# A change to a kernel

A Trainium2 kernel in raw Bass. Each change is traced through the code before it is run; then its result is given, and at the end why.

## The inputs

From the reference program:

~~~python
D_MODEL = 1024
BATCH = 1
SEQ = 256
DEPTH = 1
CTX_LEN = 256
GRID_W = 64
EPS = 1e-6
HG_HEADS = 4
HG_DK = 128
HG_DV = 128
HG_KDIM = HG_HEADS * HG_DK
HG_WIDTH = HG_HEADS * HG_DV
CHUNK = 32
HY_WIDTH = 512
HY_SHORT = 3
HY_EMB = 33
HY_FILTER_HIDDEN = 64
HY_FILTER_SCALE = 0.05
HY_DECAY_TARGET = 1e-2
HY_FAST_PCT = 0.3
HY_SLOW_PCT = 1.5
SPLIT_POINTS = (HG_KDIM, 2 * HG_KDIM, 3 * HG_KDIM, 3 * HG_KDIM + HG_WIDTH,
                3 * HG_KDIM + 2 * HG_WIDTH, 3 * HG_KDIM + 2 * HG_WIDTH + 3 * HY_WIDTH)
IN_WIDTH = 3 * HG_KDIM + 2 * HG_WIDTH + 3 * HY_WIDTH + 2 * D_MODEL
N_GROUPS = 4
EXPERTS_PER_GROUP = 8
TOP_K = 2
D_EXPERT = 512
F32 = jnp.float32
DEPTH_2 = 2
N_RET_HEADS = 4
RET_HEAD_DIM = 128
N_GLA_HEADS = 4
GLA_KEY_DIM = 64
GLA_VAL_DIM = 128
GLA_GATE_RANK = 16
GLA_GATE_NORM = 16.0
D_FF = 4 * D_MODEL
CHUNK_2 = 64
ROPE_BASE = 10000.0
LN2 = 0.6931471805599453
RET_W = N_RET_HEADS * RET_HEAD_DIM
GLA_K = N_GLA_HEADS * GLA_KEY_DIM
MIX_W = RET_W + GLA_V
def setup_inputs(seed=0):
    out = dict(first_inputs(seed))
    for name, value in second_inputs(seed + 1).items():
        if name != "x":
            out[name + "_2"] = value
    return out
def setup_inputs(seed=0):
    import zlib
    import numpy as np
    out = dict(_drawn_inputs(seed))
    spreads = {}
    factors = {'ctx': 8.0,
     'c_ctx': 8.0,
     'ada_b': 3.046,
     'norm1_g': 3.208,
     'hgrn_lb': 4.907,
     'hgrn_norm_g': 6.71,
     'hy_conv_b': 8.0,
     'hy_filt_b1': 3.816,
     'hy_filt_freq1': 5.273,
     'hy_filt_freq2': 6.138,
     'moe_router_g_b': 28.287,
     'moe_router_e_b': 24.729,
     'norm1_g_2': 4.085,
     'gla_gate_b_2': 3.722,
     'gla_norm_g_2': 8.0,
     'norm2_g_2': 4.344,
     'final_g_2': 2.712,
     'norm2_g': 2.979}
    for name, (base, spread) in spreads.items():
        noise = np.random.default_rng([zlib.crc32(name.encode()), seed]).standard_normal(out[name].shape)
        drawn = base * np.exp(spread * noise) if base else spread * noise
        out[name] = jnp.asarray(drawn.astype(out[name].dtype))
    for name, factor in factors.items():
        out[name] = (out[name] * factor).astype(out[name].dtype)
    return out
~~~

## The kernel

This version passes the check below. Parts that the changes do not touch are left out, as marked.

~~~python
from contextlib import ExitStack
import numpy as np
import concourse.bass as bass
from concourse import mybir
F32 = mybir.dt.float32
F32R = mybir.dt.float32r
BF16 = mybir.dt.bfloat16
I32 = mybir.dt.int32
ALU = mybir.AluOpType
ACT = mybir.ActivationFunctionType
AX = mybir.AxisListType
P = 128
# ... lines 13 to 49 left out
def tables():
# ... lines 51 to 63 left out
    ident = np.eye(P, dtype=f)
# ... lines 65 to 69 left out
    t["base"] = np.ascontiguousarray(np.concatenate([ident, ones, r32f, r32b, fold], axis=1))
# ... lines 71 to 118 left out
def build(nc, T, out):
    ctx = ExitStack()
    with ctx:
# ... lines 122 to 124 left out
        def S(name):
            if name not in sems:
                sems[name] = ctx.enter_context(nc.semaphore(name))
            return sems[name]
        base = sb("base", [P, 2 * P + 2 * L + 16])
# ... lines 130 to 152 left out
        ps = [ctx.enter_context(nc.psum_tensor(f"bank{b}", [P, 512], F32))[:, :] for b in range(8)]
        ident, ones = base[:, 0:P], base[:, P:2 * P]
        fold = base[:, 2 * P + 2 * L:2 * P + 2 * L + 16]
        r32 = [base[:, 2 * P:2 * P + L], base[:, 2 * P + L:2 * P + 2 * L]]
# ... lines 157 to 388 left out
        ROWT = [b2t[:, 2688:2944], b2t[:, 2944:3200]]
        COLT = b2t[:, 3200:3204]
        gmask = A(18564, 256).bitcast(I32).rearrange("p (a b) -> p a b", a=2)
        lgam = A(18820, 24)
        ROT = A3(23968, 4, L)
        def halves(flat):
            return flat.rearrange("p (a b) -> p a b", a=2)
        first_w, second_w = [A3(22944, 2, L), A3(23456, 2, L)], [halves(mrow[0]), halves(RS[:, :])]
        third_w = [[A3(18848, 2, L), A3(19360, 2, L)], [X[:, 0:2, L:2 * L], X[:, 2:4, L:2 * L]]]
        fourth_w = [[A3(19872, 2, L), A3(20384, 2, L)], [X[:, 4:6, L:2 * L], X[:, 6:8, L:2 * L]]]
        WD_RQD = [[first_w, second_w, third_w[l], fourth_w[l]] for l in range(LAYERS)]
        RVD = [A(20896 + 512 * b, 512).rearrange("p (d k v) -> p d k v", d=2, k=2) for b in range(2)]
        RKN = [A3(21920 + 256 * b, 2, P) for b in range(2)]
        RST = [A3(22432 + 256 * b, 2, P) for b in range(2)]
        RSC = [A3(23968 + 512 * b, 2, L) for b in range(3)]
        OQ = A3(2048, 4, 512)
        RMU = et[:, 48:64]
        GT1 = [H[:, 2 * d:2 * d + 2, :] for d in range(2)]
        GLg = [H[:, 4 + 2 * d:6 + 2 * d, :] for d in range(2)]
        GQM, GQD = GT1, GLg
        GKE = [A3(0, 2, 512), A3(4096, 2, 512)]
        GKM = [A3(18848, 2, 512), A3(5120, 2, 512)]
        GKN = [A3(20896, 4, L), A3(19872, 4, L)]
        GST = [A(o, 768).rearrange("p (n t v) -> p n t v", n=3, t=2) for o in (21920, 1024)]
        GSC = [A3(22944, 16, P), A3(2048, 16, P)]
        GEND = [et[:, 32:40], et[:, 40:48]]
        GOQ = A3(4096, 4, 512)
        YTh = AR3(0, 8, 512)
        YTl = [AR3(12288, 4, 512), AR3(22944, 4, 512)]
        WOh = ar_r[:, 18848:22944]
        OUT_BANK = (6, 7, 2, 3, 0, 1, 2, 3)
        def side_of(l, h, side):
            return (2 * h + side, 2 * h + side) if l == 0 else (2 * RT_H + h, h)
        HA = A3(0, 4, 512)
        HAl = AR3(0, 4, 512)
        HAh = AR3(2048, 4, 512)
        Hh = AR3(18848, KT, 512)
        W1h, W2h = ar_r[:, 4096:8192], ar_r[:, 8192:12288]
        NEXTh = [W1h[:, 0:2048], W1h[:, 2048:4096], ar_r[:, 12288:14336], ar_r[:, 22944:24992]]
        MLP_BANK = (4, 5, 2, 3)
        CSIL, CPROD = A3(12288, 2, D), A3(22944, 2, D)
        W1h_cols, W2h_rows = W1h.rearrange("p (k n) -> p k n", k=KT), W2h.rearrange("p (k n) -> p k n", k=4)
        TURNED = (0, 2, 1, 3)
        def blocks_added(call):
            return KT - 4 if call == 5 else KT - 2
        def added_before(call):
            earlier = {0: (), 1: (0,), 4: (0, 1), 5: (0, 1, 4), 6: (0, 1, 4, 5), 7: (0, 1, 4, 5, 6)}[call]
            return sum(blocks_added(c) - 1 for c in earlier)
        AHEAD = 3
        REST = [(k, 0) for k in range(AHEAD)] + [(k, s) for k in range(AHEAD, KT) for s in (1, 0)]
        def mlp_chunks(l, u, m, i):
            per = (4, 2)[l]
            return (MLP0, MLP1)[l] + per * u + (per - 1) * m, i * (32 if l == 0 else 16), i * 2 * per, per
        def phase_end(eng, name, wait=True):
            eng.drain().then_inc(S("phase"), 1)
            if wait:
                eng.wait_ge(S("phase"), 4 * (PHASES.index(name) + 1))
        class NextHigh:
            def __init__(self, j):
                self.parts = [h.rearrange("p (k n) -> p k n", k=4) for h in NEXTh[2 * j:2 * j + 2]]
            def __getitem__(self, at):
                rows_, k, c = at
                return self.parts[k // 4][rows_, k % 4, c]
        @block.tensor
        def _(pe):
            pend = [0]
            tiles = [0]
            def mm(o, l, r, start=True, stop=True, inc=None):
                ins = nc.tensor.matmul(o, l, r, start=start, stop=stop, skip_group_check=True)
                if inc is not None:
                    ins.then_inc(S(inc), 1)
                elif pend[0]:
                    ins.then_inc(used, pend[0])
                    pend[0] = 0
                return ins
            def mm3(o, w, x, start, stop, inc=None):
                mm(o, w[0], x[0], start, False)
                mm(o, w[0], x[1], False, False)
                mm(o, w[1], x[0], False, stop, inc)
            def tr(o, i, inc=None):
                ins = nc.tensor.transpose(o, i, ident)
                if inc is not None:
                    ins.then_inc(S(inc), 1)
            def keep_busy(bank, n):
                for _ in range(n):
                    mm(ps[bank], ident, base[:, 0:512])
            def flush():
                if pend[0]:
                    pe.drain().then_inc(used, pend[0])
                    pend[0] = 0
            def chunk_in(n, turns=0):
                pe.wait_ge(full[n % RING], arrived(n) + turns)
            def chunk_used(slots=1):
                flush()
                pend[0] = slots
            def tile_bank(nb=4):
                t = tiles[0]
                tiles[0] += 1
                if t >= 4:
                    pe.wait_ge(S("tile_free"), t - 3)
                return ps[(t + 1) % 4]
            def stat(call, k, n=2 * L, src=None, bank=6):
                pe.wait_ge(S("squares"), 8 * call + k + 1)
                mm(ps[bank][:, 0:n], ones, (H if src is None else src)[:, k, 0:n], k == 0, k == KT - 1, "sum_ready" if k == KT - 1 else None)
            def sums(call, n, bank=6):
                m = blocks_added(call)
                pe.wait_ge(S("squares_added"), added_before(call) + m - 1)
                for k in (0, *range(m, KT)):
                    if k:
                        pe.wait_ge(S("squares"), 8 * call + k + 1)
                    mm(ps[bank][:, 0:n], ones, H[:, k, 0:n], k == 0, k == KT - 1, "sum_ready" if k == KT - 1 else None)
            def ada(n, g, bank, v=0, V=1, ncols=512, turns=0, blk=1, release=True):
                o = ps[bank]
                chunk_in(n, turns)
                if v == 0:
                    pe.wait_ge(S("ada_out"), g + 1)
                for k in range(KT):
                    q, w = 32 * (k % 4), 14 + 16 * k - 2 * v
                    mm(o[q:q + 32, 0:ncols], silc[blk][:, w:w + 32], as_cols(n, ncols)[:, k, :], v == 0 and k < 4, v == V - 1 and k >= 4,
                       inc="ada_rows" if v == V - 1 and k == KT - 1 else None)
                if release:
                    chunk_used()
            def ada_turn(g, bank, row, V=1, ncols=512):
                pe.wait_ge(S("ada_rows_out"), g + 1)
                m = ncols // P
                for t in range(m):
                    mm(ps[bank][:, 2 * V * t:2 * V * (t + 1)], mrow[row][:, t * P:(t + 1) * P], fold[:, 0:2 * V],
                       inc="ada_turned" if t == m - 1 else None)
            def filters(d):
                for tb in range(2):
                    mm(ps[1 + tb], f_h2[0:64, tb * P:(tb + 1) * P], f_w3[0:64, d * 512:(d + 1) * 512], inc="filt_mm" if tb else None)
            def spectrum(d):
                pe.wait_ge(S("filt_dec"), d + 1)
                for ft in range(4):
                    o = ps[(0, 3, 5, 4)[ft]]
                    for tb in range(2):
                        tab = f_fw if d == 0 else f_tab.rearrange("p (a b) -> p a b", a=2)
                        mm(o, tab[:, tb, ft * P:(ft + 1) * P], f_nats[d][:, tb, :], d == 0 and tb == 0, d == 1 and tb == 1,
                           inc="filt_mm" if d and tb else None)
            pe.wait_ge(S("filter_in"), 16 * 4)
            mm(ps[0][0:64, 0:L], f_w1[0:33, :], f_z[0:33, :], inc="filt_mm")
            pe.wait_ge(S("filt_sin"), 1)
            mm(ps[0][0:64, L:2 * L], f_w2[0:64, :], f_h1[0:64, :], inc="filt_mm")
            pe.wait_ge(S("silu_c"), 1)
            ada(0, 0, 6, blk=0)
            flush()
            pe.wait_ge(S("filt_sin"), 2)
            filters(0)
            pe.wait_ge(S("base_in"), 16)
            ada_turn(0, 6, 0)
            pe.wait_ge(S("filt_dec"), 1)
            filters(1)
            spectrum(0)
            ada(1, 1, 7, blk=0)
            flush()
            ada_turn(1, 7, 1)
            sums(0, 2 * L, 1)
            ada(2, 2, 6, blk=0)
            flush()
            ada(3, 3, 7, blk=0)
            flush()
            ada_turn(2, 6, 0)
            ada_turn(3, 7, 1)
            spectrum(1)
            phase_end(pe, "filters", False)
            for j, c in enumerate(WIN_ORDER[:8]):
                n = win(j)
                def turn_rows(t):
                    if (j, t) == (5, 1):
# ... lines 558 to 757 left out
            keep_busy(7, 2)
# ... lines 759 to 780 left out
            def gather(buf, bank, inc):
                for k in range(KT):
                    for part in range(3):
                        for tb in range(TB):
                            mm(ps[bank][:, k * CAP:(k + 1) * CAP], HB[:, part, tb, k * P:(k + 1) * P], SGv[:, buf, tb, :],
# ... lines 786 to 896 left out
            for l, first, mlp in ((0, L0, MLP0), (1, L1, MLP1)):
# ... lines 898 to 961 left out
                        mm(ps[6 + side][:, sblk * L:(sblk + 1) * L], RK[:, h, side * L + sblk * P:side * L + (sblk + 1) * P],
                           RQ[:, h, side * L:(side + 1) * L], inc="r_scores" if sblk else None)
                def variance(h, bank):
                    pe.wait_ge(S("r_sq"), 4 * l + h + 1)
                    mm(ps[bank][:, 0:W], ones, OQ[:, h, 0:W], inc="r_var")
                keys_turned(0)
                for side in sides:
                    scores(0, side)
                for d in range(2):
                    for t in range(2):
                        mm(ps[(5, 1, 2, 3)[2 * d + t]], GUP[0:32, d, t * P:(t + 1) * P], DT[0:32, :], inc="gate_mm")
                for h in range(RT_H):
                    b = h % 2
                    c = l * RT_H + h
                    pe.wait_ge(S("rk_out"), c + 1)
                    pe.wait_ge(S("r_prep"), c + 1)
                    for d in range(2):
                        for tb in range(2):
                            mm(ps[4][:, L + d * P:L + (d + 1) * P], RKN[b][:, tb, :], RVD[b][:, d, tb, :], tb == 0, tb == 1,
                               "r_state" if (d, tb) == (1, 1) else None)
                    if h:
                        pe.wait_ge(S("gate_out"), 4 * l + h + 1)
                    for side in sides:
                        q, i = side_of(l, h, side)
                        pe.wait_ge(S("r_decayed"), q + 1)
                        if h < RT_H - 1:
                            scores(h + 1, side)
                        for sblk in range(2):
                            mm(ps[h][:, side * L:(side + 1) * L], RV[:, side * 2 + sblk, h * P:(h + 1) * P], RSC[i % 3][:, sblk, :],
                               (side, sblk) == (0, 0), sblk == 1 and side == 1, inc="r_intra" if sblk else None)
                    pe.wait_ge(S("r_state_out"), c + 1)
                    for d in range(2):
                        mm(ps[h][:, 0:L], RST[b][:, d, :], WD_RQD[l][h][1][:, d, :], False, d == 1, inc="r_head" if d else None)
                    if h < RT_H - 1:
                        keys_turned(h + 1)
                    if h:
                        pe.wait_ge(S("r_inverse" if h > 1 else "gate_out"), 4 * l + (h - 1 if h > 1 else 1))
                        variance(h - 1, 5)
                nx = 4 if l == 0 else 2
                order = ([2, 3, 0, 1], [3, 2, 1, 0])
                TB_, SB_ = (6, 4), (4, 6)
                def g_keys(d):
                    pe.wait_ge(S("gke_ready"), 2 * l + d + 1)
                    for ch in range(4):
                        for t in range(2):
                            tr(ps[TB_[d] + ch // 2][:, (ch % 2) * L + t * P:(ch % 2) * L + (t + 1) * P], GKE[d][:, t, ch * P:(ch + 1) * P],
                               "gk_turned" if (ch, t) in ((1, 1), (3, 1)) else None)
                def half_of(part):
                    return range(2 * part, min(nx, 2 * part + 2))
                def g_scores(d, part):
                    g = 2 * l + d
                    pe.wait_ge(S("gq_ready"), 2 * g + 1)
                    if part and nx == 4:
                        pe.wait_ge(S("g_masked"), (0, 8, 16, 20)[g] + 4)
                    for ch in half_of(part):
                        for h in range(4):
                            r = slice(64 * (h % 2), 64 * (h % 2) + 64)
                            k = ch * 2 + h // 2
                            mm(ps[SB_[d] + h % 2][:, (k % 4) * P:(k % 4 + 1) * P], GKM[d][r, h // 2, ch * P:(ch + 1) * P],
                               GQM[d][r, h // 2, ch * P:(ch + 1) * P], inc="g_scores" if h == 3 else None)
                def g_updates(d):
                    pe.wait_ge(S("gk_out"), 2 * (2 * l + d + 1))
                    for n, ch in enumerate(order[d][:3]):
                        for h in range(4):
                            r = slice(64 * (h % 2), 64 * (h % 2) + 64)
                            mm(ps[TB_[d] + n // 2][r, (n % 2) * L + (h // 2) * P:(n % 2) * L + (h // 2 + 1) * P],
                               GKN[d][:, ch, h * 64:(h + 1) * 64], GV[:, ch, h * P:(h + 1) * P], inc="g_update" if h == 3 else None)
                def g_intra(d, part):
                    pe.wait_ge(S("g_masked"), (0, 8, 16, 20)[2 * l + d] + (8 if part and nx == 4 else 4))
                    for ch in half_of(part):
                        for h in range(4):
                            mm(ps[h][:, ch * P:(ch + 1) * P], GV[:, ch, h * P:(h + 1) * P], GSC[d][:, (h % 2) * 8 + ch * 2 + h // 2, :], (d, ch) == (0, 0), False)
                def g_inter(d):
                    for n, ch in enumerate(order[d]):
                        if n == 0 or ch >= nx:
                            continue
                        pe.wait_ge(S("g_state"), 3 * (2 * l + d) + n)
                        for h in range(4):
                            r = slice(64 * (h % 2), 64 * (h % 2) + 64)
                            mm(ps[h][:, ch * P:(ch + 1) * P], GST[d][r, n - 1, h // 2, :], GQD[d][r, h // 2, ch * P:(ch + 1) * P], False, (d, n) == (1, 3),
# ... lines 1042 to 1055 stand in the diff
                g_scores(1, 0)
                g_updates(1)
                g_scores(1, 1)
                g_intra(1, 0)
                g_intra(1, 1)
                pe.wait_ge(S("gq_ready"), 4 * l + 4)
                g_inter(1)
                w_out = as_cols(first + 16)
                woh, wol = WOh.rearrange("p (k n) -> p k n", k=KT), as_cols(first + 17, slot=low)
                def out_tile(t, ks):
                    c = slice((t % 4) * P, (t % 4 + 1) * P)
                    for k in ks:
                        done = "w_out_mm" if k == KT - 1 else None
                        if t < 4:
                            mm(ps[OUT_BANK[t]][:, 0:W], w_out[:, k, c], YT[:, k, 0:W], k == 0, k == KT - 1, done)
                        else:
                            mm3(ps[OUT_BANK[t]][:, 0:W], (woh[:, k, c], wol[:, k, c]), (YTh[:, k, 0:W], YTl[k // 4][:, k % 4, 0:W]),
                                k == 0, k == KT - 1, done)
                def g_sum(h):
                    pe.wait_ge(S("g_sq"), 4 * l + h + 1)
                    if h >= 2:
                        pe.wait_ge(S("g_inverse"), 4 * l + h - 1)
                    mm(ps[4 + h % 2][:, 0:W], ones, GOQ[:, h, 0:W], inc="g_sum")
                g_sum(0)
                g_sum(1)
                chunk_in(first + 16)
                out_tile(0, (0, 1))
                g_sum(2)
                out_tile(0, (2, 3))
                g_sum(3)
                phase_end(pe, f"l{l}_att", False)
                out_tile(1, (0, 1, 2, 3))
                for k in range(4, KT):
                    pe.wait_ge(S("y_ready"), 10 * l + k + 1)
                    for t in range(2):
                        out_tile(t, (k,))
                for t in range(2, KT):
                    if t == 4:
                        pe.wait_ge(S("y_ready"), 10 * l + KT + 2)
                    if t >= 6:
                        pe.wait_ge(S("w_out_added"), 8 * l + t - 3)
                    out_tile(t, range(KT))
                    if t % 4 == 3:
                        chunk_used()
                sums(ncall, W)
                ncall += 1
                phase_end(pe, f"l{l}_out", wait=False)
                if l:
                    keep_busy(7, 2)
                pe.wait_ge(S("phase"), 4 * (PHASES.index(f"l{l}_out") + 1))
                def mlp_pair(i):
                    n = mlp
                    turns = i * (32 if l == 0 else 16)
                    for u in range(2):
                        j = i * 2 + u
                        opening = (i, u) == (0, 0)
                        def hid(nt, k):
                            c = slice(nt * P, (nt + 1) * P)
                            mm3(ps[nt][:, 0:W], (W1h_cols[:, k, c], as_cols(n, slot=low)[:, k, c]), (Hh[:, k, 0:W], Hl[:, k, 0:W]),
                                k == 0, k == KT - 1, "hid_mm" if k == KT - 1 else None)
                        early = opening and l == 0
                        if early:
                            for a in range(2):
                                ada(n + 1 + a, 7, 7, a, 2, ADA_COLS, release=False)
                        if opening or l == 0:
                            pe.wait_ge(S("w1_split"), 16 * l + 2 * j + 2)
                        if opening:
                            w1 = (W1h_cols, as_cols(n, slot=low))
                            for k in range(KT):
                                pe.wait_ge(S("normed"), 40 + 32 * l + (2 - l) * (k + 1))
                                for nt in range(3):
                                    for a in range(2):
                                        mm(ps[nt][:, 0:W], w1[a][:, k, nt * P:(nt + 1) * P], Hh[:, k, 0:W], (k, a) == (0, 0), False)
                                pe.wait_ge(S("h_split"), 8 + 16 * l + 8 + k + 1)
                                for nt in range(3):
                                    mm(ps[nt][:, 0:W], w1[0][:, k, nt * P:(nt + 1) * P], Hl[:, k, 0:W], False, k == KT - 1,
                                       "hid_mm" if k == KT - 1 else None)
                        elif l:
                            for k in range(KT):
                                if k % 4 == 0:
# ... lines 1136 to 1174 left out
                if l == 0:
                    keep_busy(0, 3)
                pe.wait_ge(S("phase"), 4 * (PHASES.index(f"l{l}_mlp") + 1))
        @block.scalar
        def _(act):
# ... lines 1180 to 1192 left out
            def mean_root(call, N, bank=6, o=RS):
                act.wait_ge(S("sum_ready"), call + 1)
                link(A_(o[:, 0:N], ps[bank][:, 0:N], ACT.Ln, bias=vec("eps")))
# ... lines 1196 to 1214 left out
            def ada_rows(g, bank, row, ncols=512):
                act.wait_ge(S("ada_rows"), g + 1)
                A_(mrow[row][:, 0:ncols], ps[bank][:, 0:ncols], ACT.Copy).then_inc(S("ada_rows_out"), 1)
# ... lines 1218 to 1431 left out
            for l in range(LAYERS):
# ... lines 1433 to 1481 left out
                def head_inverse(h, bank):
                    act.wait_ge(S("r_var"), l * RT_H + h + 1)
                    rsqrt(OQ[:, h, 0:W], ps[bank][:, 0:W], P).then_inc(S("r_inverse"), 1)
# ... lines 1485 to 1605 left out
        def _(pool):
# ... lines 1607 to 1619 left out
            bring(base[:, :], T["base"], "base_in")
# ... lines 1621 to 1654 left out
            for l in range(LAYERS):
# ... lines 1656 to 1682 left out
                pool.wait_ge(S("y_ready"), 10 * l + 4)
# ... lines 1684 to 1691 left out
                pool.wait_ge(S("y_ready"), 10 * l + KT + 2)
# ... lines 1693 to 1713 left out
        def _(dve):
# ... lines 1715 to 1723 left out
            def take_chunk(b, g, bank, c0, V=1, ncols=512):
# ... lines 1725 to 1728 left out
                nc.vector.tensor_tensor(mod[:, b, bass.ds(c0, V_), :].rearrange("p (v t) s -> p v t s", v=V),
                                        ps[bank][:, 0:2 * V_].rearrange("p (t v s) -> p v t s", t=m, v=V),
# ... lines 1731 to 2126 left out
            for l in range(LAYERS):
# ... lines 2128 to 2176 left out
                def head_norm(h):
                    dve.wait_ge(S("r_inverse"), l * 4 + h + 1)
                    link(V.tensor_tensor(OQ[:, h, 0:W], ps[h][:, 0:W], OQ[:, h, 0:W], ALU.mult))
                    V.tensor_tensor(YT[:, h, 0:W], YT[:, h, 0:W], OQ[:, h, 0:W], ALU.mult).then_inc(S("y_ready"), 1)
# ... lines 2181 to 2222 left out
                            V.tensor_copy(GST[d][:, 0], U).then_inc(S("g_state"), 1)
# ... lines 2224 to 2227 left out
                        V.tensor_tensor(GST[d][:, n], GST[d][:, n], U, ALU.add).then_inc(S("g_state"), 1)
# ... lines 2229 to 2258 left out
                for h in range(4):
                    dve.wait_ge(S("g_inverse"), 4 * l + h + 1)
                    link(V.tensor_tensor(GOQ[:, h, 0:W], ps[h][:, 0:W], GOQ[:, h, 0:W], ALU.mult))
                    V.scalar_tensor_tensor(YT[:, 4 + h, 0:W], GOQ[:, h, 0:W], vec("gla_g", l), YT[:, 4 + h, 0:W], ALU.mult, ALU.mult)\
                        .then_inc(S("y_ready"), 1)
# ... lines 2264 to 2275 left out
                i.then_inc(S("y_ready"), 1)
                dve.wait_ge(S("y_ready"), 10 * l + KT + 1)
                V.tensor_tensor(low(n), slot(n), WOh.bitcast(F32), ALU.subtract).then_inc(S("y_ready"), 1)
# ... lines 2279 to 2353 left out
    I = {k: np.asarray(v) for k, v in inputs.items()}
# ... lines 2355 to 2402 left out
~~~

## The check

Each version is built for the chip and then run in the instruction-level simulator with its race detector on. The run must end, and the outputs must be finite and agree with the reference within bounds. A version can fail by a data race, a semaphore race, a deadlock, NaN or inf, wrong values, a read of memory that it has not written, or a refusal by the build. The simulator fills memory that was never written with NaN and refuses most reads of bytes that still belong to an earlier tile.

## Change 1, to the kernel above

~~~diff
--- before.py
+++ after.py
@@ -1042,14 +1042,19 @@
                                "g_out" if (d, n) == (1, 3) else None)
                 g_keys(0)
                 pe.wait_ge(S("y_ready"), 10 * l + 1)
+                keep_busy(0, 2)
                 variance(RT_H - 1, 0)
                 pe.wait_ge(S("r_inverse"), 4 * l + 3)
                 g_scores(0, 0)
                 g_updates(0)
                 g_scores(0, 1)
+                pe.wait_ge(S("y_ready"), 10 * l + 2)
+                keep_busy(1, 2 if l == 0 else 1)
                 pe.wait_ge(S("y_ready"), 10 * l + 4)
                 g_intra(0, 0)
                 g_intra(0, 1)
+                if l:
+                    keep_busy(4, 2)
                 pe.wait_ge(S("gq_ready"), 4 * l + 2)
                 g_inter(0)
                 g_keys(1)
~~~

### Trace

1. Diff inventory.
   - After the wait `y_ready >= 10*l+1`: `keep_busy(0, 2)`, two matmuls over all 512 columns of bank 0, reading `ident` and `base[:, 0:512]`.
   - After `g_scores(0, 1)`: a wait on `y_ready` for `10*l+2`, then `keep_busy(1, 2)` for l=0 or `keep_busy(1, 1)` for l=1, writing bank 1.
   - After `g_intra(0, 1)`, only for l=1: `keep_busy(4, 2)`, writing bank 4.

2. Operands. `mm(ps[bank], ident, base[:, 0:512])` gives a [128,512] fp32 output, exactly one bank. `base` is `2*P + 2*L + 16` wide. With L=256 that is 784 columns, so 0:512 is in bounds. PE passed `base_in >= 16` in the filter part, and the load comes from `T["base"]`. The printed `keep_busy(7, 2)` reads the same bytes. The values are finite table entries.

3. Bank 0: who still reads head 0's result? `head_norm(0)` reads `ps[0]`, is linked to `V.tensor_tensor(YT[:, 0...])`, and that second instruction increments `y_ready`. Layer counts are 4 heads, 4 GLA heads and 2 more, 10 in all, so value 1 (l=0) or 11 (l=1) means head 0's multiply is done. The square pass of head 0 had to precede `variance(0, 5)`, which waited `r_sq >= 4*l+1` on PE. Both known readers are therefore ordered before the new write.

4. Could the new write destroy the variance of head 3? `variance(RT_H-1, 0)` is issued after it, with start=True, and overwrites columns 0:W. The Trainium skill's PSUM page states that PSUM writes of matmuls land in issue order, so the value that `head_inverse` reads is the variance. The `r_var` increment sits on that later matmul only. In l=1 the columns above W keep identity products, which nothing printed reads before `g_intra`.

5. Bank 1: is it free at `10*l+2`? Its earlier uses are the gate matmul (banks 5, 1, 2, 3), released by the `gate_out` wait before head 1, and then head 1's output. `head_norm(1)` raises `y_ready` to 2 or 12 after its read. Variances of heads 0 to 2 go to bank 5. `g_scores(0, *)` writes banks 4 and 5, `g_updates(0)` banks 6 and 7. No live value is in bank 1.

6. Can the new wait stall? The code already waits on `10*l+4` immediately afterwards, and between the two only `keep_busy` was added, which no other engine awaits. Whatever meets 4 meets 2 first. This adds no cycle.

7. Accumulation bits: does `g_intra` add onto identity products? `keep_busy` sets the bits across the whole of banks 0 and 1. `g_intra(0, 0)` starts with ch=0 and start `(d, ch) == (0, 0)` for each h, clearing the whole bank's bits over all 128 output partitions. ch=1 then overwrites clear columns. For l=0, ch=2 and 3 in `g_intra(0, 1)` do likewise. `g_inter` and the d=1 matmuls accumulate onto proper partial sums. No filler product survives in a sum.

8. Bank 4 in l=1: are the scores still being read? nx=2, so `half_of(0)` is ch 0,1 and `half_of(1)` is empty. Scores fill k=0..3 of banks 4 and 5. `g_intra(0, 0)` waits `g_masked >= 16+4 = 20`. The bases (0, 8, 16, 20) show exactly four increments for l=1, d=0, so 20 means all masks are done. `g_scores(1, 0)` is issued later and cannot have supplied any. The masking lines are left out, but the base table fixes the count. Bank 4 is then dead until `g_keys(1)`.

9. After it, `g_keys(1)` transposes into banks 4 and 5 in PE order, covering 4 chunks × 2 × 128 columns; its `gk_turned` increments follow the filler. `g_updates(1)` later writes with start=True. Neither reads filler data. The earlier state columns of bank 4, read under `r_state_out`, were already overwritten by `g_scores(0, 0)`.

10. Row tiles: `g_scores` uses 64-row slices, writing bank 4 or 5 by h%2. The filler next to it goes to bank 1, a different bank. The filler for bank 4 follows `g_intra`, whose K is 128, and the next `g_inter` writes banks 0 to 3. No two row tiles of one tiling mode meet in one bank through the additions.

11. Ring release: a filler without `inc` may carry `pend[0]` onto `used`. `chunk_used` is called after the chunk's reads have been issued, and matmuls complete in program order, so an increment on any later matmul is a sound release. `pend` is cleared, so the total is unchanged; only the carrier can move earlier.

12. Weighing: each new write follows its bank's last known reader through a semaphore that PE itself waits on. The riskiest access is `keep_busy(4, 2)` in layer 1, closed by the `g_masked` wait of 20 in `g_intra`; next is bank 1, closed by the new `y_ready` wait. Unseen readers of those banks are the remaining risk. The forecast is a pass.

Verdict before the run: it passes the check (chance of passing: 94 in 100).

### Result

The version passed the check.

## Why change 1 passed

A near version failed with a data race:

~~~text
PsumBankConflict: PSUM bank conflict (core 0): DVE READ(bank7) and the earlier PE WRITE(bank7) both use PSUM bank 7, partitions 0-31, and nothing orders them: the earlier instruction is PE instruction #5009 and engine DVE is only synchronized with PE instructions through #5005.
Prior Instruction I-6373 :  PE Matmult out=[dt.float32@bank7_set+256:[[512, 128], [1, 256]]] in=[dt.float32@base_set+256:[[784, 128], [1, 256]], dt.float32@base_set:[[784, 128], [1, 128]]] start_tensor_calc=True stop_tensor_calc=True tile_size=(128, 128) tile_position=(0, 0) 
[cut]
~~~

From that version to this one:

~~~diff
--- before.py
+++ after.py
@@ -470,7 +470,7 @@
                 if inc is not None:
                     ins.then_inc(S(inc), 1)
-            def keep_busy(bank, n, a=0):
+            def keep_busy(bank, n):
                 for _ in range(n):
-                    mm(ps[bank][:, a:512], ident, base[:, a:512])
+                    mm(ps[bank], ident, base[:, 0:512])
             def flush():
                 if pend[0]:
@@ -1049,5 +1049,6 @@
                 g_updates(0)
                 g_scores(0, 1)
-                keep_busy(7, 4 if l == 0 else 3, 256)
+                pe.wait_ge(S("y_ready"), 10 * l + 2)
+                keep_busy(1, 2 if l == 0 else 1)
                 pe.wait_ge(S("y_ready"), 10 * l + 4)
                 g_intra(0, 0)
~~~

The filler matmul writes a bank that another engine may still be reading or has yet to read. For bank 1 that reader is DVE in `head_norm(1)`, `V.tensor_tensor(OQ[:, h, 0:W], ps[h][:, 0:W], ...)`. The read is linked ahead of the multiply that raises `y_ready`, so `pe.wait_ge(S("y_ready"), 10 * l + 2)` puts it before `keep_busy(1, ...)`. `g_intra` later restarts bank 1 with `(d, ch) == (0, 0)`, so no filler product stays in a sum.

The near version placed `keep_busy(7, ..., 256)` straight after `g_updates(0)` and `g_scores(0, 1)`. With `TB_[0] = 6`, update n=2 lands in bank 7, columns 0 to 255, and DVE later reads the updates, it appears as `U`, whose definition is left out. The filler wrote columns 256 to 511 of the same bank, as the message's `bank7_set+256` shows. PE had no wait for that read, and DVE was only synchronized with PE instructions through #5005 when the filler is #5009, so "nothing orders them". The printed part of the message names no DVE instruction; the reader is likely the n=2 update in `GST`. Disjoint columns do not help: the message states the rule per bank and partitions, and the Trainium skill's PSUM page says that different bytes of one bank and quadrant still collide.

Banks 0 and 4 follow the same pattern, behind `y_ready` at `10 * l + 1` and, in layer 1, `g_masked` at 20.

On a chip. No chip run of this version is shown, and a pass in the simulator leaves that open.

The trace in hindsight. The forecast was right. Step 5 decided it: bank 1 is released by the second `y_ready` increment of the layer, and banks 6 and 7 belong to `g_updates(0)`. Steps 3 and 8 do the same for banks 0 and 4. Recounted: 4 + 4 + 2 increments of `y_ready` per layer, and 20 - 16 = 4 masks for layer 1, d=0. Step 8 rested on left-out masking lines, inferred from the table `(0, 8, 16, 20)`, and step 3 on the unseen squaring pass of head 0. The pass agrees with both in the simulator and settles the doubt about unseen readers there only.

To carry over. When filler matmuls are added to keep TensorE busy, find the last read of the target PSUM bank by any other engine and the semaphore wait on PE that follows it; writing other columns of that bank gives no protection.
